# A change to a kernel

A Trainium2 kernel in Tile. Each change is traced through the code before it is run; then its result is given, and at the end why.

## The inputs

From the reference program:

~~~python
D_MODEL = 1024
BATCH = 1
SEQ = 256
DEPTH = 2
GRID_W = 64
CTX_LEN = 256
MLA_HEADS = 8
MLA_Q_LORA = 384
MLA_KV_LORA = 256
MLA_NOPE = 64
MLA_ROPE = 32
MLA_V = 64
MLA_WIDTH = MLA_HEADS * MLA_V
ROPE_BASE = 10000.0
Q_BLOCK = 128
CONV_WIDTH = 512
CONV_K = 3
RW_HEADS = 8
RW_HEAD = 64
RW_WIDTH = RW_HEADS * RW_HEAD
RW_DECAY_LORA = 64
RW_ICLR_LORA = 64
RW_GATE_LORA = 128
RW_GN_EPS = 64e-5
RW_IN = 3 * RW_WIDTH + 2 * RW_DECAY_LORA + 2 * RW_ICLR_LORA + RW_GATE_LORA
N_BRANCH = 3
IN_SPLITS = (MLA_Q_LORA, MLA_KV_LORA, MLA_ROPE, CONV_WIDTH, CONV_WIDTH, CONV_WIDTH, RW_IN, N_BRANCH * D_MODEL)
D_IN = MLA_Q_LORA + MLA_KV_LORA + MLA_ROPE + 3 * CONV_WIDTH + RW_IN + N_BRANCH * D_MODEL
D_FF = -(-(8 * D_MODEL) // (3 * 256)) * 256
LN_EPS = 1e-5
RMS_EPS = 1e-6
kernel_name = "hybrid_mla_conv_rwkv7_dit_prefix"
F32 = jnp.float32
~~~

The reference program's inputs, by name, type and shape:

~~~text
x: float32 [1, 256, 1024]
c: float32 [1, 1024]
ctx: float32 [1, 256, 1024]
c_ctx: float32 [1024]
mod_w: float32 [2, 1024, 6144]
mod_b: float32 [2, 6144]
w_in: float32 [2, 1024, 7200]
q_norm: float32 [2, 384]
w_uq: float32 [2, 384, 768]
kv_norm: float32 [2, 256]
w_ukv: float32 [2, 256, 1024]
w_o_attn: float32 [2, 512, 1024]
conv_w: float32 [2, 3, 512]
w_o_conv: float32 [2, 512, 1024]
rw_mu: float32 [2, 1920]
rw_w0: float32 [2, 2, 512]
rw_w_up: float32 [2, 2, 64, 512]
rw_a0: float32 [2, 2, 512]
rw_a_up: float32 [2, 2, 64, 512]
rw_g_up: float32 [2, 128, 512]
rw_k_k: float32 [2, 512]
rw_k_a: float32 [2, 512]
rw_r_k: float32 [2, 512]
rw_gn_g: float32 [2, 512]
rw_gn_b: float32 [2, 512]
w_o_rwkv: float32 [2, 512, 1024]
w_out: float32 [2, 1024, 1024]
ln1_g: float32 [2, 1024]
ln1_b: float32 [2, 1024]
ffn_w13: float32 [2, 1024, 5632]
ffn_w2: float32 [2, 2816, 1024]
ln2_g: float32 [2, 1024]
ln2_b: float32 [2, 1024]
~~~

## The kernel

This version passes the check below. Parts that the changes do not touch are left out, as marked.

~~~python
from contextlib import ExitStack, contextmanager
import numpy as np
import concourse.bass as bass
import concourse.tile as tile
from concourse import mybir
from concourse._compat import with_exitstack
F32 = mybir.dt.float32
F32R = mybir.dt.float32r
ACTF = mybir.ActivationFunctionType
ALU = mybir.AluOpType
AX = mybir.AxisListType
PSUM = bass.MemoryType.PSUM
DRAM = bass.MemoryType.DRAM
D = 1024
T = 512
HT = 256
NL = 2
DFF = 2816
KF = DFF // 128
HEADS = 8
C = 64
CEXP = float(np.exp(-0.5))
ALPHA = float((2.0 * NL) ** 0.25)
LN_EPS = 1e-5
RMS_EPS = 1e-6
GN_EPS = 64e-5
SM_SCALE = float(96.0 ** -0.5)
_VEC = [("q_norm", 3), ("kv_norm", 2), ("conv_w", 12), ("rw_mu", 15), ("rw_w0", 8), ("rw_a0", 8), ("rw_k_k", 4),
        ("rw_k_a", 4), ("rw_r_k", 4), ("rw_gn_g", 4), ("rw_gn_b", 4), ("mod_b", 48), ("ln1_g", 8), ("ln1_b", 8),
        ("ln2_g", 8), ("ln2_b", 8)]
VOFF = {}
_o = 0
for _n, _c in _VEC:
    VOFF[_n] = _o
    _o += _c
NV = _o
M_CQ, M_CKV, M_KR, M_RW, M_CH, M_CB, M_CC, M_GT = 0, 3, 5, 6, 21, 25, 29, 33
R_WD, R_AD, R_K, R_R, R_V, R_GD = 0, 1, 2, 6, 10, 14
NM_IN = 57
M_START = 4
N_EARLY = (24, 24)
N_CONV = (2, 1)
BC = 4
X_AT = 0
N_FFN = 10
N_LN1 = (2, 7)
LATE_AT = (2, 4, 6, 8)
MG = 2
CP = 6
CONV_AT = (20, 4)
WO_EARLY = (2, 0)
MODS = ((((0, 2), (0, 3), (0, 4), (0, 5), (1, 0)), ((1, 1), (1, 2))), (((1, 3), (1, 4)), ((1, 5),)))
FLUSH = (30, 30)
DV = 0
ZS = 0
UB = 1
U3 = (1, 0)
VB = 1
END_D = 832
SHARE = ((3, 3, 0), (3, 5, 0))
@with_exitstack
def body(ctx: ExitStack, tc: tile.TileContext, A: dict, out: bass.AP, dbg=None, upto=None):
    nc = tc.nc
    pe, act, dve, pool, sp = nc.tensor, nc.scalar, nc.vector, nc.gpsimd, nc.sync
    cst = ctx.enter_context(tc.tile_pool(name="cst", bufs=1))
    ring = ctx.enter_context(tc.tile_pool(name="ring", bufs=3))
    xmp = ctx.enter_context(tc.tile_pool(name="xmp", bufs=1))
    psg = ctx.enter_context(tc.tile_pool(name="psg", bufs=2, space=PSUM))
    psp = [None]
    drp = ctx.enter_context(tc.tile_pool(name="drp", bufs=1, space=DRAM))
    extra = [0, 0]
    def pg():
        if extra[0]:
            extra[1] = (extra[1] + 1) % (extra[0] + 2)
            if extra[1] < extra[0]:
                return psp[0].tile([128, 512], F32, tag="x", name="pg", bufs=extra[0])
        return psg.tile([128, 512], F32, tag="g", name="pg")
    def pr(tag, bufs=1):
        return psp[0].tile([128, 512], F32, tag=tag, name="p_" + tag, bufs=bufs)
    @contextmanager
    def banks(name, lent=0):
        with tc.tile_pool(name=name, bufs=1, space=PSUM, reuse_waits="tile") as p:
            psp[0] = p
            extra[0] = lent
            yield
            psp[0] = None
            extra[0] = 0
    def ct(name, shape, dt=F32):
        return cst.tile(shape, dt, name=name, tag=name)
    def tap(name, ap):
        if dbg is not None and name in dbg:
            sp.dma_start(out=dbg[name], in_=ap)
    ident = ct("ident", [128, 128])
    ones = ct("ones", [128, 128])
    bones = ct("bones", [128, 128])
    mask = ct("mask", [128, 320])
    sel = ct("sel", [128, 128])
    sv = ct("sv", [128, NL, NV])
    mhalf = ct("mhalf", [128, 1])
    cvec = ct("cvec", [128, 8, 2])
    cs = ct("cs", [128, CP + 256])
    pick = ct("pick", [128, 8])
    ebias = ct("ebias", [128, 2])
    ssq = ct("ssq", [128, 5, 4])
    rsd = ct("rsd", [128, 8])
    modT = [ct(f"modT{l}", [128, 6, 8, 2]) for l in range(NL)]
    hv = [ct(f"hv{l}", [128, 24]) for l in range(NL)]
    modA = ct("modA", [128, 8, 2])
    modB = ct("modB", [128, 8, 2])
    sp.dma_start(out=cvec, in_=A["cvec"])
    sp.dma_start(out=ident, in_=A["ident"])
    sp.dma_start(out=sv, in_=A["sv"])
    pool.memset(mhalf, -0.5)
    pool.memset(cs, 0.0)
    pool.memset(ebias[:, 0:1], -0.5 * CEXP)
    pool.memset(ebias[:, 1:2], 0.5 * CEXP)
    act.activation(out=cs[:, CP:].rearrange("p (k c) -> p k c", c=32)[:, :, 0:2], in_=cvec, func=ACTF.Silu)
    def col(l, name, i=0):
        o = VOFF[name] + i
        return sv[:, l, o:o + 1]
    for l in range(NL):
        w0 = VOFF["rw_w0"]
        dve.tensor_scalar(out=hv[l][:, 0:16], in0=sv[:, l, w0:w0 + 16], scalar1=0.5, scalar2=None, op0=ALU.mult)
        ka = VOFF["rw_k_a"]
        dve.tensor_scalar(out=hv[l][:, 16:20], in0=sv[:, l, ka:ka + 4], scalar1=0.5, scalar2=None, op0=ALU.mult)
        dve.tensor_scalar(out=hv[l][:, 20:24], in0=sv[:, l, ka:ka + 4], scalar1=-0.5, scalar2=1.0, op0=ALU.mult,
                          op1=ALU.add)
    def dt_(name, shape):
        return drp.tile(shape, F32, name=name, tag=name)
    feat_d = [[dt_(f"feat{l}_{m}", [128, T]) for m in range(15)] for l in range(NL)]
    gate_d = [[dt_(f"gate{l}_{m}", [128, T]) for m in range(24)] for l in range(NL)]
    cq_d = [[dt_(f"cq{l}_{m}", [128, T]) for m in range(6)] for l in range(NL)]
    vtm_d = [dt_(f"vtm{l}", [T, 512]) for l in range(NL)]
    tm_d = [[dt_(f"tm{h}_{z}", [4, 128, 512]) for z in range(2)] for h in range(2)]
    yf_d = [[dt_(f"yf{l}_{h}", [128, 4 * HT]) for h in range(2)] for l in range(NL)]
    br_d = [[[dt_(f"br{l}_{b}_{h}", [128, T]) for h in range(4)] for b in range(3)] for l in range(NL)]
    res_d = [[dt_(f"res{s}_{t}", [128, D]) for t in range(4)] for s in range(3)]
    modr_d = [dt_(f"modr{l}", [6, 2, D]) for l in range(NL)]
    cnt, share = [0], [3]
    def wload(src, shape, pl=None, tag=None, nb=None, to=None):
        w, n = shape[-1], int(np.prod(shape[1:]))
        raw = ring.tile([128, 1024], F32, tag="raw", name="raw", bufs=3)
        sp.dma_start(out=raw[:, :n].rearrange("p (a b) -> p a b", b=w), in_=src)
        his, los = [], []
        for i, o in enumerate(range(0, n, 512)):
            m = min(512, n - o)
            if to:
                hi, lo = (t[:, o:o + m] for t in to)
            else:
                p = pl or ring
                hi = p.tile([128, 512], F32R, tag=tag or "hi", name="hi", bufs=nb or 4)[:, 0:m]
                lo = p.tile([128, 512], F32R, tag=tag or "lo", name="lo", bufs=nb or 4)[:, 0:m]
            r = raw[:, o:o + m]
            cnt[0] += 1
            e = pool if share[0] and cnt[0] % share[0] == 0 else dve
            act.copy(out=hi, in_=r)
            e.tensor_tensor(out=lo, in0=r, in1=hi.bitcast(F32), op=ALU.subtract)
            his.append(hi)
            los.append(lo)
        def part(ts):
            return lambda k: ts[k * w // 512][:, k * w % 512:k * w % 512 + w]
        return part(his), part(los)
    def mm3(ps, wh, wl, xh, xl, first, last):
        pe.matmul(ps, wh, xh, start=first, stop=False, skip_group_check=True)
        pe.matmul(ps, wh, xl, start=False, stop=False, skip_group_check=True)
        pe.matmul(ps, wl, xh, start=False, stop=last, skip_group_check=True)
    def split(src, hi, lo, scale=None):
        if scale is None:
            act.copy(out=hi, in_=src)
            dve.tensor_tensor(out=lo, in0=src, in1=hi.bitcast(F32), op=ALU.subtract)
        else:
            act.mul(out=hi, in_=src, mul=scale)
            dve.scalar_tensor_tensor(out=lo, in0=src, scalar=scale, in1=hi.bitcast(F32), op0=ALU.mult,
                                     op1=ALU.subtract)
    def mod(ps, l, i, kk, j, pl=None):
        raw = (pl or ring).tile([128, 8, 128], F32, tag="raw", name="raw", bufs=8 if pl else 3)
        sp.dma_start(out=raw, in_=A["modw"][l, 8 * i + kk])
        for k in range(8):
            o = CP + 32 * k - 2 * j
            pe.matmul(ps[32 * (k % 4):32 * (k % 4) + 32, 0:128], cs[:, o:o + 32], raw[:, k],
                      start=(j == 0 and k < 4), stop=(k >= 4), skip_group_check=True)
    def mod_out(ps, n):
        row = cst.tile([128, 128], F32, tag="modrow", name="modrow", bufs=1)
        act.copy(out=row, in_=ps[:, 0:128])
        pe.matmul(ps[:, 128:128 + 2 * n], row, pick[:, 0:2 * n], start=True, stop=True)
        return ps[:, 128:128 + 2 * n].rearrange("p (j z) -> p j z", z=2)
    def mod_bias(l, i, k0, n):
        b = VOFF["mod_b"] + 8 * i + k0
        return sv[:, l, b:b + n].unsqueeze(2).to_broadcast([128, n, 2])
    def mod_rows(l, i, bank=None):
        pt = (bank or pg)()
        pe.transpose(pt[0:16, 0:128], modT[l][:, i].rearrange("p a z -> p (a z)"), ident)
        row = cst.tile([128, 128], F32, tag="modrow", name="modrow", bufs=1)[0:16]
        act.copy(out=row, in_=pt[0:16, 0:128])
        sp.dma_start(out=modr_d[l][i].rearrange("z (a p) -> a z p", p=128), in_=row)
    def mod_list(todo, bank=None):
        for l, i in todo:
            for k0 in range(0, 8, MG):
                ps = []
                for j in range(MG):
                    def f(l=l, i=i, k0=k0, j=j, ps=ps):
                        if j == 0:
                            ps.append((bank or pg)())
                        mod(ps[0], l, i, k0 + j, j)
                        if j == MG - 1:
                            dve.tensor_tensor(out=modT[l][:, i, k0:k0 + MG], in0=mod_out(ps[0], MG),
                                              in1=mod_bias(l, i, k0, MG), op=ALU.add)
                    yield f
            if i in (2, 5):
                yield lambda l=l, i=i: mod_rows(l, i, bank)
    def mod_cols(l, sub):
        sh, sc = modT[l][:, 3 * sub], modT[l][:, 3 * sub + 1]
        dve.tensor_scalar(out=modA, in0=sc, scalar1=1.0, scalar2=None, op0=ALU.add)
        ll, nm = (l, "ln1") if sub else (l - 1, "ln2")
        g = sv[:, ll, VOFF[nm + "_g"]:VOFF[nm + "_g"] + 8].unsqueeze(2).to_broadcast([128, 8, 2])
        b = sv[:, ll, VOFF[nm + "_b"]:VOFF[nm + "_b"] + 8].unsqueeze(2).to_broadcast([128, 8, 2])
        dve.tensor_tensor(out=modB, in0=modA, in1=b, op=ALU.mult)
        dve.tensor_tensor(out=modB, in0=modB, in1=sh, op=ALU.add)
        dve.tensor_tensor(out=modA, in0=modA, in1=g, op=ALU.mult)
    def to_fm(src, tt, h, xf, dst):
        z = 0 if tt < 2 else 1
        pt = pr("f", 6)
        ks = slice(4 * h, 4 * h + 4)
        for k in range(4):
            pe.transpose(pt[:, k * 128:(k + 1) * 128], src[:, (4 * h + k) * 128:(4 * h + k + 1) * 128], ident)
        for k in range(4):
            kk = 4 * h + k
# ... lines 228 to 234 left out
    def new_xm():
        return (xmp.tile([128, 8, T], F32R, tag="xh", name="xh"), xmp.tile([128, 8, T], F32R, tag="xl", name="xl"))
    def pow_mhalf(out_, in_, n):
        e = mhalf[0:out_.shape[0]]
        for _ in out_.shape[2:]:
            e = e.unsqueeze(2)
        e = e.to_broadcast(list(out_.shape))
        pool.tensor_tensor(out=out_, in0=in_, in1=e, op=ALU.pow)
    def bcast_rows(src, stg):
        t = stg.tile([128, D], F32, tag="bc", name="bc", bufs=BC)
        act.dma_start(out=t, in_=src.partition_broadcast(128))
        return t
    def residual(z, acc, gz, xr, stg):
        st = stg.tile([128, 2, 6], F32, tag="st", name="st", bufs=2)
# ... lines 249 to 253 left out
        mv = stg.tile([128, 2], F32, tag="mv", name="mv", bufs=2)
        dve.bn_aggr(out=mv, in_=st)
        rs = stg.tile([128, 3], F32, tag="rs", name="rs", bufs=2)
# ... lines 257 to 259 left out
    def post(l, sub, accs, stg, dst, res_in, res_out):
# ... lines 261 to 265 left out
        def res_load(tt):
            xrs[tt] = stg.tile([128, D], F32, tag="xr", name="xr", bufs=2)
            sp.dma_start(out=xrs[tt], in_=res_in(tt))
# ... lines 269 to 277 left out
        def end(tt):
# ... lines 279 to 281 left out
            zt = stg.tile([128, D], F32, tag="zt", name="zt", bufs=2)
            mv, rs = residual(zt, accs[tt], gz[1], xr, stg)
            xo = stg.tile([128, D], F32, tag="xfo", name="xo", bufs=2)
            s = slice(END_D, D)
            dve.tensor_scalar(out=rs[:, 2:3], in0=mv[:, 0:1], scalar1=rs[:, 1:2], scalar2=-1.0, op0=ALU.mult,
                              op1=ALU.mult)
            act.activation(out=xo[:, s], in_=zt[:, s], func=ACTF.Identity, scale=rs[:, 1:2], bias=rs[:, 2:3])
            pool.tensor_tensor(out=xo[:, s], in0=xo[:, s], in1=gb[:, s], op=ALU.mult)
            pool.tensor_tensor(out=xo[:, s], in0=xo[:, s], in1=bb[:, s], op=ALU.add)
            act.dma_start(out=res_out(tt)[:, s], in_=xo[:, s])
            for s in (slice(0, END_D // 2), slice(END_D // 2, END_D)):
                dve.scalar_tensor_tensor(out=xo[:, s], in0=zt[:, s], scalar=mv[:, 0:1], in1=gb[:, s], op0=ALU.subtract,
                                         op1=ALU.mult)
                dve.scalar_tensor_tensor(out=xo[:, s], in0=xo[:, s], scalar=rs[:, 1:2], in1=bb[:, s], op0=ALU.mult,
                                         op1=ALU.add)
                sp.dma_start(out=res_out(tt)[:, s], in_=xo[:, s])
        def one(tt):
# ... lines 299 to 304 left out
            zt = stg.tile([128, D], F32, tag="zt", name="zt", bufs=2)
            mv, rs = residual(zt, accs[tt], gz[z], xr, stg)
            xf = stg.tile([128, 8, 128], F32, tag="xfo", name="xf", bufs=2)
            for h in range(2):
                s = slice(h * 512, (h + 1) * 512)
                dve.tensor_scalar(out=zt[:, s], in0=zt[:, s], scalar1=mv[:, 0:1], scalar2=rs[:, 1:2], op0=ALU.subtract,
                                  op1=ALU.mult)
                to_fm(zt, tt, h, xf, dst)
            xo = stg.tile([128, D], F32, tag="xfo", name="xo", bufs=2)
            pool.tensor_tensor(out=xo, in0=zt, in1=gb, op=ALU.mult)
            pool.tensor_tensor(out=xo, in0=xo, in1=bb, op=ALU.add)
            if res_out(tt) is not None:
                sp.dma_start(out=res_out(tt), in_=xo)
        return end if last else one
    def gemm_in(l, m, xh, xl, c0, c1):
        wh, wl = wload(A["win"][l, m], [128, 8, 128])
        ps = pg()
        for k in range(8):
            mm3(ps[:, c0:c1], wh(k), wl(k), xh[:, k, c0:c1], xl[:, k, c0:c1], k == 0, k == 7)
        return ps
    def seg(a):
        return a.rearrange("p (s t) -> p s t", t=HT)
    def layer(l, xh=None, xl=None, pre=()):
# ... lines 328 to 333 left out
        def mod_step(n=1):
            for _ in range(n):
                f = next(mods, None)
                if f:
                    f()
        mix = ExitStack()
        with ExitStack() as rws:
            cp = rws.enter_context(tc.tile_pool(name=f"cv{l}", reuse_waits="tile", bufs=4, side="right"))
            def stage(name):
                return cp.tile([128, 2, HT + 2], F32, tag="sg", name=name)
            def rt(name, shape, dt=F32, bufs=1):
                return rp.tile(shape, dt, tag=name, name=name, bufs=bufs)
            def feature(m, ps):
                lat_only = last and (R_R <= m < R_V or m == R_GD)
                a = 1 if lat_only else 0
                pp = stage("pp")
                (dve if DV and l and m < R_K + 4 else pool).memset(pp[:, a:2, 0:HT + 2:HT + 1], 0.0)
                act.copy(out=pp[:, a:2, 1:HT + 1], in_=seg(ps)[:, a:2])
                nb = stage("nb")
                n_ = nb[:, a:2, 0:HT]
                pool.tensor_tensor(out=n_, in0=pp[:, a:2, 0:HT], in1=pp[:, a:2, 2:HT + 2], op=ALU.add)
                dve.scalar_tensor_tensor(out=n_, in0=n_, scalar=0.5, in1=pp[:, a:2, 1:HT + 1], op0=ALU.mult,
                                         op1=ALU.subtract)
                dve.scalar_tensor_tensor(out=n_, in0=n_, scalar=col(l, "rw_mu", m), in1=pp[:, a:2, 1:HT + 1],
                                         op0=ALU.mult, op1=ALU.add)
                if m in (R_WD, R_GD):
                    act.activation(out=n_, in_=n_, func=ACTF.Tanh, scale=1.0 if m == R_WD else 0.5)
                if m == R_GD:
                    dve.tensor_scalar(out=n_, in0=n_, scalar1=0.5, scalar2=0.5, op0=ALU.mult, op1=ALU.add)
                sp.dma_start(out=seg(feat_d[l][m])[:, a:2], in_=n_)
                if last and R_K <= m < R_K + 4:
                    norms(l, rt, n_, stage("k2")[:, :, 0:HT], m - R_K, nst)
                if last and R_V <= m < R_GD:
                    by_token(m, n_, stage("vo").rearrange("p s t -> p (s t)")[:, 0:T])
            def by_token(m, v, o):
                pt = pr(f"c{m % 2}")
                for tt in range(4):
                    pe.transpose(pt[:, tt * 128:(tt + 1) * 128], v[:, tt // 2, (tt % 2) * 128:(tt % 2 + 1) * 128], ident)
                act.copy(out=o, in_=pt)
                c = slice((m - R_V) * 128, (m - R_V + 1) * 128)
                sp.dma_start(out=vtm_d[l][:, c].rearrange("(a p) c -> p a c", p=128),
                             in_=o.rearrange("p (a c) -> p a c", c=128))
            m0, nst = 0, {}
            if l == 0:
                xh, xl = start(feature)
                m0 = M_START
            rp = rws.enter_context(tc.tile_pool(name=f"rw{l}", reuse_waits="tile", bufs=1))
            for n, w, bufs in (("kf", HT, 2), ("kk", HT, 2), ("rr", HT, 2), ("tw", HT, 2), ("ta", HT, 2), ("di", HT, 2),
                               ("bp", HT, 2), ("FM", 512, 2), ("fd", HT, 1), ("fi", HT, 1),
                               ("lw", HT, 1 if U3[l] else 2), ("iv", 256, 1)) + ((("tms", 512, 2),) if last else (("pad", 2560, 1),)):
                rt(n, [128, w], bufs=bufs)
            if U3[l]:
                rt("wa", [128, 4 * HT], F32R)
                rt("uhl", [128, 512], F32R, UB)
            else:
                rt("twd", [128, HT])
                rt("ad", [128, HT])
            mix.enter_context(banks(f"psm{l}", 0 if last else 1))
            late_f = [R_R, R_R + 1, R_R + 2, R_R + 3, R_GD] if last else []
            def feat_gemm(m):
                feature(m, pre[m - R_K] if 0 <= m - R_K < len(pre) else gemm_in(l, M_RW + m, xh, xl, HT if m in late_f else 0, T))
# ... lines 395 to 407 left out
            S = [None, None]
# ... lines 409 to 423 left out
            for i in range(6):
                a = s0 if i < 3 else 0
                ps = gemm_in(l, M_CQ + i, xh, xl, a * HT, T)
                t = stage("cqs")
                act.copy(out=t[:, a:2, 0:HT], in_=seg(ps)[:, a:2])
                sp.dma_start(out=seg(cq_d[l][i])[:, a:2], in_=t[:, a:2, 0:HT])
                if i < 5:
                    sq = stage("sqs")
                    act.activation(out=sq[:, a:2, 0:HT], in_=t[:, a:2, 0:HT], func=ACTF.Square)
                    pst = pg()
                    for tt in range(2 * a, 4):
                        pe.matmul(pst[:, tt:tt + 1], sq[:, tt // 2, (tt % 2) * 128:(tt % 2 + 1) * 128], ones[:, 0:1],
                                  start=(tt == 2 * a), stop=True, skip_group_check=True)
                    act.copy(out=ssq[:, i, 2 * a:4], in_=pst[:, 2 * a:4])
            o = q0 // 128
            for i, c, n in ((0, 0, 384), (3, 4, 256)):
                k = o if i == 0 else 0
                r = rsd[:, c + k:c + 4]
                dve.tensor_tensor(out=r, in0=ssq[:, i, k:4], in1=ssq[:, i + 1, k:4], op=ALU.add)
                if i == 0:
                    dve.tensor_tensor(out=r, in0=r, in1=ssq[:, 2, k:4], op=ALU.add)
                dve.tensor_scalar(out=r, in0=r, scalar1=1.0 / n, scalar2=RMS_EPS, op0=ALU.mult, op1=ALU.add)
            pow_mhalf(rsd[:, o:8], rsd[:, o:8], 8 - o)
            def gate(i):
                ps = gemm_in(l, M_GT + i, xh, xl, q0, T)
                gt = stage("gt")
                act.activation(out=gt[:, s0:2, 0:HT], in_=seg(ps)[:, s0:2], func=ACTF.Tanh, scale=0.5)
                sp.dma_start(out=seg(gate_d[l][i])[:, s0:2], in_=gt[:, s0:2, 0:HT])
            def conv(i):
                ps = gemm_in(l, M_CH + i, xh, xl, q0, T)
                hs = stage("hs")
                h_ = hs[:, s0:2, 0:HT]
                act.copy(out=h_, in_=seg(ps)[:, s0:2])
                ps = gemm_in(l, M_CC + i, xh, xl, q0, T)
                u = stage("u")
                pool.memset(u[:, s0:2, 0:HT + 2:HT + 1], 0.0)
                dve.tensor_tensor(out=u[:, s0:2, 1:HT + 1], in0=seg(ps)[:, s0:2], in1=h_, op=ALU.mult)
                act.mul(out=h_, in_=u[:, s0:2, 0:HT], mul=col(l, "conv_w", i))
                for j in (1, 2):
                    dve.scalar_tensor_tensor(out=h_, in0=u[:, s0:2, j:HT + j], scalar=col(l, "conv_w", 4 * j + i),
                                             in1=h_, op0=ALU.mult, op1=ALU.add)
                mod_step(N_CONV[l])
                ps = gemm_in(l, M_CB + i, xh, xl, q0, T)
# ... lines 467 to 486 left out
        gp = mid.enter_context(tc.tile_pool(name=f"mg{l}", reuse_waits="tile", bufs=1, side="right"))
        brt = [[gp.tile([128, 2, T], F32R, tag="bra", name="bra", bufs=4) for h in range(4)] if b == 0 else None
               for b in range(3)]
        acc, mg = [], {}
        def branch(b):
            if not acc:
                acc.extend(gp.tile([128, T], F32, tag="acc", name="acc", bufs=8) for m in range(8))
            if b:
                brt[b] = []
                for h in range(4):
                    t = gp.tile([128, T], F32, tag="gts", name="brs", bufs=3)
                    sp.dma_start(out=t[:, q0:T], in_=br_d[l][b][h][:, q0:T])
                    hl = gp.tile([128, 2, T], F32R, tag="br", name="br", bufs=4)
# ... lines 500 to 503 left out
        def merge(bi, b, m2):
            br = brt[b]
            wh, wl = wload(A["wo"][l, b, m2], [128, 4, 256])
            for j in range(2):
                m = 2 * m2 + j
                gt = gp.tile([128, T], F32, tag="gts", name="gts", bufs=3)
# ... lines 510 to 520 left out
        def early(n):
            for m2 in range(n):
                if m2 == 0:
                    branch(1)
                merge(0, 1, m2)
        with tc.tile_pool(name=f"att{l}", reuse_waits="tile", bufs=1) as ap:
            def at(name, shape, dt=F32, bufs=1):
                return ap.tile(shape, dt, tag=name, name=name, bufs=bufs)
            def t2(name, tag="t2", bufs=5):
                return ap.tile([128, T], F32, tag=tag, name=name, bufs=bufs)
# ... lines 531 to 559 left out
            qT = xmp.tile([128, HEADS, T], F32, tag="xh", name="qT")[0:96]
            kT = xmp.tile([128, HEADS, T], F32, tag="xl", name="kT")[0:96]
            def rotate(dst, ps, lat_only):
                if not lat_only:
                    act.copy(out=dst[64:96, 0:HT], in_=ps[64:96, 0:HT])
                t1 = at("rot", [128, HT])
                dve.tensor_tensor(out=t1[64:96], in0=ps[96:128, HT:T], in1=rope[96:128], op=ALU.mult)
                dve.tensor_tensor(out=dst[64:96, HT:T], in0=ps[64:96, HT:T], in1=rope[64:96], op=ALU.mult)
                pool.tensor_tensor(out=dst[64:96, HT:T], in0=dst[64:96, HT:T], in1=t1[64:96], op=ALU.add)
# ... lines 569 to 626 left out
        s4p = ff.enter_context(tc.tile_pool(name=f"s4{l}", reuse_waits="tile", bufs=16))
        def s4(name, shape, dt=F32):
            return s4p.tile(shape, dt, tag="s4", name=name)
# ... lines 630 to 636 left out
        for k in range(8):
            raw = ring.tile([128, 1024], F32, tag="raw", name="raw", bufs=3)
# ... lines 639 to 645 left out
        with ff, tc.tile_pool(name=f"ff{l}", reuse_waits="tile", bufs=1) as fp, banks(f"psf{l}"):
            x2 = [fp.tile([128, 8, T], F32R, tag=t, name=t, bufs=1) for t in ("x2h", "x2l")]
            accs = {}
            for t, w, n in (("st", 12, 2), ("mv", 2, 2), ("rs", 3, 2), ("zt", D, 2), ("xfo", D, 2), ("bc", D, BC), ("xr", D, 2)):
                fp.tile([128, w], F32, tag=t, name=t, bufs=n)
            def pf():
                return pr("f", 6)
            def res1(tt):
                return A["xall"][tt * 128:(tt + 1) * 128] if l == 0 else res_d[1][tt]
            def x2_out(tt, part):
                return x2[part][:, :, tt * 128:(tt + 1) * 128]
# ... lines 657 to 671 left out
            def wout(tt):
                t_ = slice(tt * 128, (tt + 1) * 128)
                bk = pg if tt == tts[0] else pf
                accs[tt] = [bk(), bk()]
                for h in range(2):
                    for k in range(8):
                        mm3(accs[tt][h], mgh[:, k, t_], mgl[:, k, t_], wo[h][k][:, 0], wo[h][k][:, 1], k == 0, k == 7)
# ... lines 679 to 684 left out
            for m in range(KF):
# ... lines 686 to 692 left out
                su = fp.tile([128, T], F32, tag="xr", name="su", bufs=2)
                act.activation(out=su[:, q0:T], in_=pw[0][:, q0:T], func=ACTF.Silu)
                dve.tensor_tensor(out=su[:, q0:T], in0=su[:, q0:T], in1=pw[1][:, q0:T], op=ALU.mult)
                if m < 8:
# ... lines 697 to 705 left out
            late = [fp.tile([128, 4, 1024], F32R, tag=t, name="late", bufs=1) for t in ("x2h", "x2l")]
            G = 5
            ws = {}
            def ffn2(tt, k, hs=(0, 1)):
                t_ = slice(tt * 128, (tt + 1) * 128)
                for h in hs:
                    s = slice(h * 512, (h + 1) * 512)
                    mm3(accs[tt][h], hh[k][0][:, t_], hh[k][1][:, t_], ws[k][0](h), ws[k][1](h), k == 0,
                        k == KF - 1)
            def w2load(k):
                j = k - (KF - 4)
                ws[k] = wload(A["ffn_w2"][l, k * 128:(k + 1) * 128].rearrange("p (h c) -> p h c", h=2), [128, 2, 512],
                              to=(late[0][:, j], late[1][:, j]) if j >= 0 else None)
# ... lines 719 to 727 left out
            def w2(tt):
                for hs in ((0,), (1,)):
                    for k in range(KF - G, KF):
                        ffn2(tt, k, hs)
# ... lines 732 to 736 left out
            def nx_out(tt, part):
                return nxt[part][:, :, tt * 128:(tt + 1) * 128]
# ... lines 739 to 742 left out
    def norms(l, rt, k_, sq, hp, st):
        act.activation(out=sq, in_=k_, func=ACTF.Square, scale=col(l, "rw_k_k", hp))
        if hp == 0:
            st["sum"] = pr("y")
            st["rn"] = rt("FM", [128, 4, 128], bufs=2).rearrange("p t (h e) -> p t h e", e=32)
            st["rn8"] = rt("rn8", [128, 4, 4, 2])
            pool.memset(st["rn"], 0.0)
        p = st["sum"][:, 0:32].rearrange("p (t h e) -> p t h e", t=4, e=2)
        for t in range(4):
            pe.matmul(p[:, t, hp], sq[:, t // 2, (t % 2) * 128:(t % 2 + 1) * 128], bones[:, 0:128:64],
                      start=(hp == 0 and t == 0), stop=True, skip_group_check=True)
        r = st["rn8"][:, :, hp]
        dve.tensor_scalar(out=r, in0=p[:, :, hp], scalar1=1e-24, scalar2=None, op0=ALU.max)
        pow_mhalf(st["rn"][:, :, hp, 0:2], r, 8)
    def norms_t(rn, rt):
        prt = pr("y")
        for t in range(4):
            pe.transpose(prt[:, t * 128:(t + 1) * 128], rn[:, t].rearrange("p h e -> p (h e)"), ident)
        rnT = rt("rnT", [128, T])
        dve.tensor_copy(out=rnT, in_=prt)
        return rnT
    def rwkv_half(l, half, last, rt, S, rnT):
        read = not (last and half == 0)
        h0 = half * HT
        ncol = 128 if read else 64
        fd = feat_d[l]
        def fload(m, name, bufs):
            t = rt(name, [128, HT], bufs=bufs)
            sp.dma_start(out=t, in_=fd[m][:, h0:h0 + HT])
            return t
        if U3[l]:
            wa = rt("wa", [128, 2, 2, HT], F32R)
            for i, m in enumerate((R_WD, R_AD)):
                split(fload(m, "tw", 2), wa[:, i, 0], wa[:, i, 1])
        else:
            wa = [fload(R_WD, "twd", 1), fload(R_AD, "ad", 1)]
        sfx = "" if read else "a"
        AR = [rt(f"AR{z}{sfx}", [128, 2, 4, 4, ncol]) for z in range(2)]
        LB = rt(f"LB{sfx}", [128, 2, 4, 4, ncol])
        if not last:
            TM = [rt(f"TM{z}", [128, 4, 4, 128]) for z in range(2)]
        PC = rt("PC", [128, 2, 4, 4], bufs=2)
        first = rt("fd", [128, HT])
        firsti = rt("fi", [128, HT])
        pool.memset(first, 0.0)
        pool.memset(firsti, 3.0e38)
        def v4(a):
            return a.rearrange("p (j t) -> p j t", t=C)
        kks = {}
        def stage1(hp, z):
            if z == 0:
                kf = fload(R_K + hp, "kf", 2)
                pb = pr("u" if last else "c1")
                pe.matmul(pb[:, 0:HT], sel[32 * hp:32 * hp + 2], rnT[32 * hp:32 * hp + 2, h0:h0 + HT], start=True, stop=True)
                kk = rt("kk", [128, HT], bufs=2)
                dve.scalar_tensor_tensor(out=kk, in0=kf, scalar=col(l, "rw_k_k", hp), in1=pb[:, 0:HT], op0=ALU.mult,
                                         op1=ALU.mult)
                up = rt("lw", [128, 2, 128], bufs=1 if U3[l] else 2)
# ... lines 801 to 803 left out
                if U3[l]:
                    uhl = rt("uhl", [128, 2, 2, 128], F32R, UB)
                    act.copy(out=uhl[:, 0], in_=up)
                    pool.tensor_tensor(out=uhl[:, 1], in0=up, in1=uhl[:, 0].bitcast(F32), op=ALU.subtract)
                    up = uhl
                kks[hp] = (kf, kk, fload(R_R + hp, "rr", 2) if read else None, up)
            kf, kk, rr, up = kks[hp]
            rv = (lambda a: a) if z == 0 else (lambda a: a[:, ::-1])
            zz = slice(64 * z, 64 * z + 64)
            pu = pr("u" if last else f"c{z}")
            for i in range(2):
                o = pu[:, i * HT:(i + 1) * HT]
                if U3[l]:
                    mm3(o, up[zz, 0, i], up[zz, 1, i], wa[zz, i, 0], wa[zz, i, 1], True, True)
                else:
                    pe.matmul(o, up[zz, i], wa[i][zz], start=True, stop=True)
            tw = rt("tw", [128, HT], bufs=2)
            act.activation(out=tw, in_=rv(pu[:, 0:HT]), func=ACTF.Tanh, scale=0.5,
                           bias=hv[l][:, 4 * z + hp:4 * z + hp + 1])
            ta = rt("ta", [128, HT], bufs=2)
            act.activation(out=ta, in_=rv(pu[:, HT:T]), func=ACTF.Tanh, scale=0.5,
                           bias=hv[l][:, 8 + 4 * z + hp:8 + 4 * z + hp + 1])
            di = rt("di", [128, HT], bufs=2)
            act.activation(out=di, in_=tw, func=ACTF.Exp, scale=0.5 * CEXP, bias=ebias[:, 1:2])
            act.activation(out=tw, in_=tw, func=ACTF.Exp, scale=-0.5 * CEXP, bias=ebias[:, 0:1])
            pool.tensor_copy(out=first[:, 0:HT:C], in_=tw[:, 0:HT:C])
            pool.tensor_copy(out=firsti[:, 0:HT:C], in_=di[:, 0:HT:C])
            P, Pi = tw, di
            dve.tensor_tensor_scan(out=P, data0=tw, data1=first, initial=1.0, op0=ALU.mult, op1=ALU.max)
            dve.tensor_tensor_scan(out=Pi, data0=di, data1=firsti, initial=1.0, op0=ALU.mult, op1=ALU.min)
            pool.tensor_copy(out=PC[:, z, :, hp], in_=P[:, C - 1:HT:C])
            bp = rt("bp", [128, HT], bufs=2)
            dve.scalar_tensor_tensor(out=bp, in0=ta, scalar=1.0, in1=rv(kk), op0=ALU.add, op1=ALU.mult)
            act.activation(out=ta, in_=ta, func=ACTF.Identity, scale=hv[l][:, 16 + hp:17 + hp],
                           bias=hv[l][:, 20 + hp:21 + hp])
            pool.tensor_tensor(out=ta, in0=ta, in1=rv(kf), op=ALU.mult)
            return P, Pi, bp, ta, rv(kk), rr
        def stage2(hp, z, P, Pi, bp, ta, kkr, rr):
            FM = rt("FM", [128, 4, 128], bufs=2)
            for e in range(2):
                r = slice(64 * e, 64 * e + 64)
                b0, k0 = (0, 64) if e == 0 else (64, 0)
                P4 = v4(P[r])
                dve.scalar_tensor_tensor(out=FM[r, :, b0:b0 + 64], in0=v4(bp[r]), scalar=0.5, in1=v4(Pi[r]),
                                         op0=ALU.mult, op1=ALU.mult)
                rc = (lambda a: v4(a)) if z == 0 else (lambda a: v4(a)[:, :, ::-1])
                pool.tensor_tensor(out=FM[r, :, k0:k0 + 64], in0=rc(ta[r]), in1=rc(Pi[r]), op=ALU.mult)
                al = AR[z][r, e, hp]
                dve.tensor_tensor(out=al[:, :, 1:64], in0=v4(kkr[r])[:, :, 1:64], in1=P4[:, :, 0:63], op=ALU.mult)
                act.copy(out=al[:, :, 0:1], in_=v4(kkr[r])[:, :, 0:1])
                if read:
                    if z == 0:
                        pool.tensor_tensor(out=al[:, :, 64:128], in0=v4(rr[r]), in1=P4, op=ALU.mult)
                    else:
                        pool.tensor_tensor(out=al[:, :, 64:128], in0=v4(rr[r])[:, ::-1, :], in1=P4[:, :, ::-1],
                                           op=ALU.mult)
            for e in range(2):
                r = slice(64 * e, 64 * e + 64)
                o = slice(64 - 64 * e, 128 - 64 * e)
                ps = pr("G", 2)
                for j in range(4):
                    pe.matmul(ps[:, j * 128:j * 128 + ncol], FM[r, j], AR[z][r, e, hp, j, 0:ncol], start=True, stop=True)
                p4 = ps.rearrange("p (j t) -> p j t", t=128)
                act.copy(out=LB[64 * e:64 * e + 32, z, hp, :, 0:64], in_=p4[64 * e:64 * e + 32, :, 0:64])
                ro = slice(64 * e + 32, 64 * e + 64)
                act.copy(out=LB[ro, z, hp, :, 0:32], in_=p4[ro, :, 32:64])
                if read:
                    dve.tensor_tensor(out=LB[r, z, hp, :, 64:128], in0=p4[r, :, 64:128],
                                      in1=mask[r, 64 + 192 * z:128 + 192 * z].unsqueeze(1).to_broadcast([64, 4, 64]), op=ALU.mult)
                dve.tensor_tensor(out=AR[z][o, e, hp, :, 0:ncol], in0=p4[o, :, 0:ncol],
                                  in1=mask[o, 128 * z:128 * z + ncol].unsqueeze(1).to_broadcast([64, 4, ncol]), op=ALU.mult)
            ps = pr("G", 2) if last else pr("y")
            for j in range(4):
                pe.transpose(ps[:, j * 128:(j + 1) * 128], FM[:, j], ident)
            tm = rt("tms", [128, 4, 128], bufs=2) if last else TM[z][:, hp]
            act.copy(out=tm, in_=ps.rearrange("p (j t) -> p j t", t=128))
            if last:
                sp.dma_start(out=tm_d[half][z][:, :, hp * 128:(hp + 1) * 128].rearrange("j p t -> p j t"), in_=tm)
        units = [(hp, z) for hp in range(4) for z in range(2)]
        nxt = stage1(*units[0])
        for n, u in enumerate(units):
            cur = nxt
            if n + 1 < len(units):
# ... lines 887 to 895 left out
        for j in range(31):
# ... lines 897 to 899 left out
            dve.tensor_tensor(out=tv, in0=Gd[:, j + 1:32, j:j + 1].to_broadcast([128, n, w]),
                              in1=Ti[:, j:j + 1, 0:w].to_broadcast([128, n, w]), op=ALU.mult)
            dve.tensor_tensor(out=Ti[:, j + 1:32, 0:w], in0=Ti[:, j + 1:32, 0:w], in1=tv, op=ALU.subtract)
        Tn = rt("sq", [128, 32, 32], bufs=2)
        dve.transpose(out=Tn.rearrange("t c s -> t s c"), in_=Ti.rearrange("c t s -> c s t"))
        dve.transpose(out=LBv[:, :, 0:32].rearrange("s c t -> s t c"), in_=Ti)
        for e in range(2):
            ro = slice(64 * e + 32, 64 * e + 64)
            act.copy(out=LBv[ro, :, 32:64], in_=LBv[ro, :, 0:32])
            pool.memset(LBv[ro, :, 0:32], 0.0)
        Y1 = rt("sq", [128, 32, 32], bufs=2)
        for g in range(2):
            ps = pr("y") if last else pr("G", 2)
            pv = ps.rearrange("p (c s) -> p c s", s=32)
            for i in range(16):
                for e in range(2):
                    r, o = 64 * e, 64 * e + 32
                    c = 16 * g + i
                    pe.matmul(pv[o:o + 32, i], LBv[r:r + 32, c, 32:64], Tn[r:r + 32, c], start=True, stop=True,
                              tile_position=(r, o))
            for e in range(2):
                o = 64 * e + 32
                act.copy(out=Y1[o:o + 32, 16 * g:16 * g + 16], in_=pv[o:o + 32])
        for g in range(2):
            ps = pr("y") if last else pr("G", 2)
            pv = ps.rearrange("p (c s) -> p c s", s=32)
            for i in range(16):
                for e in range(2):
                    r, o = 64 * e, 64 * e + 32
                    c = 16 * g + i
                    pe.matmul(pv[r:r + 32, i], Y1[o:o + 32, c], LBv[o:o + 32, c, 32:64], start=True, stop=True,
                              tile_position=(o, r))
            for e in range(2):
                r = 64 * e
                act.mul(out=LBv[r:r + 32, 16 * g:16 * g + 16, 32:64], in_=pv[r:r + 32], mul=-1.0)
        if l == 0:
            tap(f"AR0{half}", AR[0])
            tap(f"AR1{half}", AR[1])
            tap(f"LB{half}", LB)
        SVt = [[None] * 5, [None] * 5]
# ... lines 940 to 956 left out
        for j in range(4):
            for z in range(2):
# ... lines 959 to 961 left out
                if j == 0:
                    for r, e in ((slice(0, 64), 0), (slice(64, 128), 1)):
                        if half or not ZS:
                            pool.tensor_copy(out=sv_[r, e], in_=S[z][r])
# ... lines 966 to 969 left out
                for hp in range(4):
                    for e in range(2):
                        pe.matmul(p3[64 * e:64 * e + 64, hp], AR[z][:, e, hp, j, 0:64], sv_[:, e, hp], start=True,
                                  stop=True)
                Zs = rt("Zs", [128, 256], bufs=2).rearrange("p (h t) -> p h t", t=C)
                act.copy(out=Zs, in_=p3)
# ... lines 976 to 1020 left out
        fd = feat_d[l]
        def fload(m, name, bufs):
            t = at(name, [128, HT], bufs=bufs)
            sp.dma_start(out=t, in_=fd[m][:, h0:h0 + HT])
            return t
# ... lines 1026 to 1055 left out
        for hp in range(4):
# ... lines 1057 to 1069 left out
    def start(feature):
        xh, xl = new_xm()
        with tc.tile_pool(name="ini", bufs=1, reuse_waits="tile") as ip, banks("psi"):
            xts = []
            def x_load(h):
                xt = ip.tile([128, 4, 512], F32, tag="x0", name="x0", bufs=2)
                (sp if h else act).dma_start(out=xt, in_=A["xall"].rearrange("(t p) c -> p t c", p=128)[:, :, h * 512:(h + 1) * 512])
                xts.append(xt)
# ... lines 1078 to 1080 left out
            for k in range(8):
# ... lines 1082 to 1091 left out
                xf = ip.tile([128, T], F32, tag="xf", name="xf", bufs=3)
# ... lines 1093 to 1115 left out
def pack(inputs):
    f = {k: np.asarray(v) for k, v in inputs.items()}
    A = {}
# ... lines 1119 to 1142 left out
    mu = f["rw_mu"]
    mu = np.concatenate([mu[:, 1536:1792], mu[:, 512:1024], mu[:, 0:512], mu[:, 1024:1536], mu[:, 1792:]], -1)
    vec = dict(f, rw_mu=mu)
    sv = np.concatenate([vec[n].reshape(NL, -1) for n, _ in _VEC], -1)
# ... lines 1147 to 1154 left out
    A["mask"] = np.tile(mk, (2, 1)).astype(np.float32)
# ... lines 1156 to 1159 left out
    A["pick"] = np.tile(np.eye(32, 8), (4, 1)).astype(np.float32)
# ... lines 1161 to 1166 left out
def kernel(**inputs):
# ... lines 1168 to 1173 left out
    for name, a in pack(inputs).items():
        arrays[f"in_{name}_dram"] = a
        A[name] = nc.dram_tensor(f"in_{name}_dram", a.shape, _mybir.dt.from_np(a.dtype), kind="ExternalInput").ap()
    o = nc.dram_tensor("out_0_dram", (HT, D), F32, kind="ExternalOutput").ap()
# ... lines 1178 to 1182 left out
~~~

## The check

Each version is built for the chip and then run in the instruction-level simulator with its race detector on. The run must end, and the outputs must be finite and agree with the reference within bounds. A version can fail by a data race, a semaphore race, a deadlock, NaN or inf, wrong values, a read of memory that it has not written, or a refusal by the build. The simulator fills memory that was never written with NaN and refuses most reads of bytes that still belong to an earlier tile. Tile gives a tile its slot at its first write; tiles of one tag take their slots in the order in which the code first writes them, while other ready work may be reordered; a deadlock over slots is found when the kernel is built.

## Change 1, to the kernel above

~~~diff
--- before.py
+++ after.py
@@ -100,7 +100,6 @@
     cvec = ct("cvec", [128, 8, 2])
     cs = ct("cs", [128, CP + 256])
     pick = ct("pick", [128, 8])
-    ebias = ct("ebias", [128, 2])
     ssq = ct("ssq", [128, 5, 4])
     rsd = ct("rsd", [128, 8])
     modT = [ct(f"modT{l}", [128, 6, 8, 2]) for l in range(NL)]
@@ -112,19 +111,21 @@
     sp.dma_start(out=sv, in_=A["sv"])
     pool.memset(mhalf, -0.5)
     pool.memset(cs, 0.0)
-    pool.memset(ebias[:, 0:1], -0.5 * CEXP)
-    pool.memset(ebias[:, 1:2], 0.5 * CEXP)
     act.activation(out=cs[:, CP:].rearrange("p (k c) -> p k c", c=32)[:, :, 0:2], in_=cvec, func=ACTF.Silu)
     def col(l, name, i=0):
         o = VOFF[name] + i
         return sv[:, l, o:o + 1]
     for l in range(NL):
         w0 = VOFF["rw_w0"]
-        dve.tensor_scalar(out=hv[l][:, 0:16], in0=sv[:, l, w0:w0 + 16], scalar1=0.5, scalar2=None, op0=ALU.mult)
+        dve.tensor_scalar(out=sv[:, l, w0:w0 + 16], in0=sv[:, l, w0:w0 + 16], scalar1=0.5, scalar2=None, op0=ALU.mult)
         ka = VOFF["rw_k_a"]
-        dve.tensor_scalar(out=hv[l][:, 16:20], in0=sv[:, l, ka:ka + 4], scalar1=0.5, scalar2=None, op0=ALU.mult)
-        dve.tensor_scalar(out=hv[l][:, 20:24], in0=sv[:, l, ka:ka + 4], scalar1=-0.5, scalar2=1.0, op0=ALU.mult,
+        dve.tensor_scalar(out=hv[l][:, 0:4], in0=sv[:, l, ka:ka + 4], scalar1=-0.5, scalar2=1.0, op0=ALU.mult,
                           op1=ALU.add)
+        dve.tensor_scalar(out=sv[:, l, ka:ka + 4], in0=sv[:, l, ka:ka + 4], scalar1=0.5, scalar2=None, op0=ALU.mult)
+        mu = VOFF["rw_mu"]
+        dve.tensor_scalar(out=hv[l][:, 4:19], in0=sv[:, l, mu:mu + 15], scalar1=-1.0, scalar2=1.0, op0=ALU.mult,
+                          op1=ALU.add)
+        dve.tensor_scalar(out=sv[:, l, mu:mu + 15], in0=sv[:, l, mu:mu + 15], scalar1=0.5, scalar2=None, op0=ALU.mult)
     def dt_(name, shape):
         return drp.tile(shape, F32, name=name, tag=name)
     feat_d = [[dt_(f"feat{l}_{m}", [128, T]) for m in range(15)] for l in range(NL)]
@@ -352,8 +353,7 @@
                 nb = stage("nb")
                 n_ = nb[:, a:2, 0:HT]
                 pool.tensor_tensor(out=n_, in0=pp[:, a:2, 0:HT], in1=pp[:, a:2, 2:HT + 2], op=ALU.add)
-                dve.scalar_tensor_tensor(out=n_, in0=n_, scalar=0.5, in1=pp[:, a:2, 1:HT + 1], op0=ALU.mult,
-                                         op1=ALU.subtract)
+                act.mul(out=pp[:, a:2, 1:HT + 1], in_=pp[:, a:2, 1:HT + 1], mul=hv[l][:, 4 + m:5 + m])
                 dve.scalar_tensor_tensor(out=n_, in0=n_, scalar=col(l, "rw_mu", m), in1=pp[:, a:2, 1:HT + 1],
                                          op0=ALU.mult, op1=ALU.add)
                 if m in (R_WD, R_GD):
@@ -379,7 +379,7 @@
                 m0 = M_START
             rp = rws.enter_context(tc.tile_pool(name=f"rw{l}", reuse_waits="tile", bufs=1))
             for n, w, bufs in (("kf", HT, 2), ("kk", HT, 2), ("rr", HT, 2), ("tw", HT, 2), ("ta", HT, 2), ("di", HT, 2),
-                               ("bp", HT, 2), ("FM", 512, 2), ("fd", HT, 1), ("fi", HT, 1),
+                               ("bp", HT, 2), ("FM", 768, 2), ("fd", HT, 1),
                                ("lw", HT, 1 if U3[l] else 2), ("iv", 256, 1)) + ((("tms", 512, 2),) if last else (("pad", 2560, 1),)):
                 rt(n, [128, w], bufs=bufs)
             if U3[l]:
@@ -782,10 +782,9 @@
         if not last:
             TM = [rt(f"TM{z}", [128, 4, 4, 128]) for z in range(2)]
         PC = rt("PC", [128, 2, 4, 4], bufs=2)
-        first = rt("fd", [128, HT])
-        firsti = rt("fi", [128, HT])
-        pool.memset(first, 0.0)
-        pool.memset(firsti, 3.0e38)
+        again = rt("fd", [128, HT])
+        pool.memset(again, 1.0)
+        pool.memset(again[:, 0:HT:C], 0.0)
         def v4(a):
             return a.rearrange("p (j t) -> p j t", t=C)
         kks = {}
@@ -819,33 +818,30 @@
                     pe.matmul(o, up[zz, i], wa[i][zz], start=True, stop=True)
             tw = rt("tw", [128, HT], bufs=2)
             act.activation(out=tw, in_=rv(pu[:, 0:HT]), func=ACTF.Tanh, scale=0.5,
-                           bias=hv[l][:, 4 * z + hp:4 * z + hp + 1])
+                           bias=col(l, "rw_w0", 4 * z + hp))
             ta = rt("ta", [128, HT], bufs=2)
             act.activation(out=ta, in_=rv(pu[:, HT:T]), func=ACTF.Tanh, scale=0.5,
-                           bias=hv[l][:, 8 + 4 * z + hp:8 + 4 * z + hp + 1])
+                           bias=col(l, "rw_a0", 4 * z + hp))
+            pool.tensor_scalar(out=tw, in0=tw, scalar1=1.0, scalar2=None, op0=ALU.add)
+            dve.tensor_tensor_scan(out=tw, data0=again, data1=tw, initial=0.0, op0=ALU.mult, op1=ALU.add)
             di = rt("di", [128, HT], bufs=2)
-            act.activation(out=di, in_=tw, func=ACTF.Exp, scale=0.5 * CEXP, bias=ebias[:, 1:2])
-            act.activation(out=tw, in_=tw, func=ACTF.Exp, scale=-0.5 * CEXP, bias=ebias[:, 0:1])
-            pool.tensor_copy(out=first[:, 0:HT:C], in_=tw[:, 0:HT:C])
-            pool.tensor_copy(out=firsti[:, 0:HT:C], in_=di[:, 0:HT:C])
             P, Pi = tw, di
-            dve.tensor_tensor_scan(out=P, data0=tw, data1=first, initial=1.0, op0=ALU.mult, op1=ALU.max)
-            dve.tensor_tensor_scan(out=Pi, data0=di, data1=firsti, initial=1.0, op0=ALU.mult, op1=ALU.min)
+            act.activation(out=Pi, in_=tw, func=ACTF.Exp, scale=0.5 * CEXP)
+            act.activation(out=P, in_=tw, func=ACTF.Exp, scale=-0.5 * CEXP)
             pool.tensor_copy(out=PC[:, z, :, hp], in_=P[:, C - 1:HT:C])
             bp = rt("bp", [128, HT], bufs=2)
             dve.scalar_tensor_tensor(out=bp, in0=ta, scalar=1.0, in1=rv(kk), op0=ALU.add, op1=ALU.mult)
-            act.activation(out=ta, in_=ta, func=ACTF.Identity, scale=hv[l][:, 16 + hp:17 + hp],
-                           bias=hv[l][:, 20 + hp:21 + hp])
+            act.activation(out=ta, in_=ta, func=ACTF.Identity, scale=col(l, "rw_k_a", hp),
+                           bias=hv[l][:, hp:hp + 1])
             pool.tensor_tensor(out=ta, in0=ta, in1=rv(kf), op=ALU.mult)
             return P, Pi, bp, ta, rv(kk), rr
         def stage2(hp, z, P, Pi, bp, ta, kkr, rr):
-            FM = rt("FM", [128, 4, 128], bufs=2)
+            FM = rt("FM", [128, 4, 192], bufs=2)
+            dve.scalar_tensor_tensor(out=FM[:, :, 64:128], in0=v4(bp), scalar=0.5, in1=v4(Pi), op0=ALU.mult, op1=ALU.mult)
             for e in range(2):
                 r = slice(64 * e, 64 * e + 64)
-                b0, k0 = (0, 64) if e == 0 else (64, 0)
+                k0 = 128 if e == 0 else 0
                 P4 = v4(P[r])
-                dve.scalar_tensor_tensor(out=FM[r, :, b0:b0 + 64], in0=v4(bp[r]), scalar=0.5, in1=v4(Pi[r]),
-                                         op0=ALU.mult, op1=ALU.mult)
                 rc = (lambda a: v4(a)) if z == 0 else (lambda a: v4(a)[:, :, ::-1])
                 pool.tensor_tensor(out=FM[r, :, k0:k0 + 64], in0=rc(ta[r]), in1=rc(Pi[r]), op=ALU.mult)
                 al = AR[z][r, e, hp]
@@ -862,7 +858,7 @@
                 o = slice(64 - 64 * e, 128 - 64 * e)
                 ps = pr("G", 2)
                 for j in range(4):
-                    pe.matmul(ps[:, j * 128:j * 128 + ncol], FM[r, j], AR[z][r, e, hp, j, 0:ncol], start=True, stop=True)
+                    pe.matmul(ps[:, j * 128:j * 128 + ncol], FM[r, j, 64 - 64 * e:192 - 64 * e], AR[z][r, e, hp, j, 0:ncol], start=True, stop=True)
                 p4 = ps.rearrange("p (j t) -> p j t", t=128)
                 act.copy(out=LB[64 * e:64 * e + 32, z, hp, :, 0:64], in_=p4[64 * e:64 * e + 32, :, 0:64])
                 ro = slice(64 * e + 32, 64 * e + 64)
@@ -874,7 +870,9 @@
                                   in1=mask[o, 128 * z:128 * z + ncol].unsqueeze(1).to_broadcast([64, 4, ncol]), op=ALU.mult)
             ps = pr("G", 2) if last else pr("y")
             for j in range(4):
-                pe.transpose(ps[:, j * 128:(j + 1) * 128], FM[:, j], ident)
+                for e in range(2):
+                    r = slice(64 * e, 64 * e + 64)
+                    pe.transpose(ps[:, j * 128 + 64 * e:j * 128 + 64 * e + 64], FM[r, j, 64 - 64 * e:192 - 64 * e], ident[r, r])
             tm = rt("tms", [128, 4, 128], bufs=2) if last else TM[z][:, hp]
             act.copy(out=tm, in_=ps.rearrange("p (j t) -> p j t", t=128))
             if last:
~~~

### Trace

1. Hunks in order.
- The `ebias` tile and its two memsets are removed.
- The constants loop halves `sv` in place for w0/a0, k_a and mu. `hv[l]` now holds 1−0.5·k_a in columns 0:4 and 1−mu in columns 4:19.
- `feature`: an in-place `act.mul` on `pp` replaces one DVE op.
- Pool `rw{l}`: `FM` grows 512→768 columns with 2 bufs, and tag `fi` is dropped.
- `first`/`firsti` are replaced by `again` (tag `fd`).
- `stage1`: biases come from `sv`, and one additive scan plus two Exp replace two multiplicative scans.
- `stage2`: `FM` is [128,4,192], and one DVE op fills columns 64:128.
- The G matmuls take a 128-column window of `FM`.
- Each 128-partition transpose becomes two 64-partition transposes into the same PSUM tile.

2. Constants. VOFF: q_norm 0, kv_norm 3, conv_w 5, rw_mu 17, rw_w0 32, rw_a0 40, rw_k_k 48, rw_k_a 52. `w0:w0+16` is 32:48, exactly w0 and a0, as in the old `hv[:,0:16]`. The `hv[l][:,0:4]` op reads k_a before the line that halves it, and `hv[l][:,4:19]` reads mu before it is halved. Tile tracks these write-after-read pairs on `sv`. Each halving runs once per layer, and each op is exactly in place. Column 18 fits in the 24 of `hv`. Whether left-out lines read these `sv` columns or old `hv` columns cannot be seen.

3. `feature`. The old value was n = mu·(0.5(prev+next) − cur) + cur = 0.5mu·(prev+next) + (1−mu)·cur. The new code forms prev+next on pool, scales `pp[:, a:2, 1:HT+1]` by `hv[:,4+m]` = 1−mu, then computes `n_*col(rw_mu) + pp` with mu halved. The algebra matches. Could the `act.mul` overwrite `pp` before the pool add reads it? The add is traced first and reads columns 0:HT and 2:HT+2, which overlap the write, so Tile adds the wait. For m=14 the column is 18:19. A [128,1] pointer `mul` from SBUF is a per-partition scale, which the Trainium skill's ScalarE page allows.

4. Decay. The old per-element factor was exp(−0.5C·tw − 0.5C) = exp(−0.5C(tw+1)). Its running product restarted every 64 columns: at a chunk start, state·d ≤ d, so `max` with `first` gave d. The new scan is state = again·state + (tw+1). At t=0 it gives 0·0 + x0, at t=63 the sum of 64 terms, at t=64 0·state + x64, and at t=192 another restart. So P = exp(−0.5C·sum) is the same product. The sum is at most 128, so the exponent is at most 0.3033·128 = 38.8 and Pi ≤ 7e16, finite in fp32. `Pi` is computed from `tw` before `P` overwrites `tw`. `again` is fully written by the memset of 1.0, then the strided zeros follow on the same partitions. Both scan inputs start at partition 0. The removed copies into `first` take only their own waits with them. No fault here.

5. `ta` affine: scale `col(rw_k_a)` = 0.5k_a and bias `hv[:,hp]` = 1−0.5k_a equal the old columns 16+hp and 20+hp.

6. Space. `FM` adds 2×256×4 = 2048 B per partition, `fi` frees 1024 B, and `ebias` goes. The net growth is about 1 KiB, and the total cannot be formed from the printed lines. `norms` takes a 512-column tile of tag `FM`, which fits the larger slot.

7. `FM` layout. For e=0 (partitions 0:64), b is at 64:128 and k at 128:192. The window is 64:192 = [b|k], as before. For e=1 (partitions 64:128), k is at 0:64 and b at 64:128. The window is 0:128 = [k|b], also as before. The unwritten corners, `FM[0:64,:,0:64]` and `FM[64:128,:,128:192]`, lie outside both windows, so no unwritten read occurs. The G matmuls still allocate `ps = pr("G", 2)` inside the e loop, so each row half has its own PSUM tile.

8. Transpose values. The input is [64 partitions, 128], the output [128, 64], with `ident[r, r]` starting on the same partition as the data. For j=0, e=0 writes columns 0:64 and e=1 writes 64:128. For j=3 they write 384:448 and 448:512. Old output column p of block j was source partition p, and the new column 64e+p' is source partition 64e+p'. All 512 columns are written before `act.copy(out=tm, ...)`. Nothing accumulates, so the clearing of written-bits does not matter. The values agree.

9. Transpose banks. `ps = pr("G", 2) if last else pr("y")` is one [128,512] fp32 tile, which is one 2 KiB bank, allocated outside both loops. The eight writes alternate: (j0,e0) rows 0:64, (j0,e1) rows 64:128, (j1,e0) rows 0:64, through (j3,e1). Every write covers PSUM partitions 0:128, so all four quadrants.
- Are these different row tiles? The Trainium skill's TensorE page says the row position comes from the partition where the operands start, here 0 and 64, and that matmuls in distinct row groups run concurrently, a few ns apart.
- Is the shared bank allowed? The Trainium skill's PSUM page says different row tiles may not access one bank at once and software must synchronise them. It reports a collision in one bank × quadrant even at disjoint columns, with error 1004 from 4 fp32 columns; these writes have 64.
- Does anything order them? Tile gives two TensorE instructions queue order only. The columns are disjoint, so no data dependency exists, and all inputs are ready together because the G matmuls have already waited on `FM`. No instruction lies between consecutive transposes.

The old code used all 128 rows per transpose, a single row tile. The conflict is new.

10. Does the `tile_position=(r, o)` code contradict step 9? There, e=0 has rows 0:32 writing partitions 32:64 and e=1 has rows 64:96 writing partitions 96:128. The second loop writes 0:32 and 64:96. Those pairs share a bank but never a quadrant. `p3[64*e:64*e+64, hp]` uses all 128 rows. `pr(f"c{z}")` separates z=0 from z=1 in the non-last layer, and one `pb` serves one `sel` matmul. The new transposes differ, because two row tiles write the same quadrants back to back.

11. Weighing. Steps 2 to 8 show equal arithmetic, no unwritten read and no new slot cycle. The build could refuse on about 1 KiB of growth, which is possible but unshown. The fault of step 9 is structural and recurs in every `stage2`, first at l=0, half 0, hp=0, z=0, between (j0,e0) and (j0,e1) in bank `y`. The forecast is a PSUM bank conflict reported as a race, and a pass only if the detector treats PE queue order as sufficient.

Verdict before the run: it fails with a data race (chance of passing: 22 in 100).

### Result

The version failed with a data race.

~~~text
PsumBankConflict: PSUM bank conflict (core 0): PE WRITE(p_y_1380) and the earlier PE WRITE(p_y_1380) both use PSUM bank 3, partitions 0-31, and nothing orders them: the earlier instruction is PE instruction #579 and engine PE is only synchronized with PE instructions through #574. PSUM collision: two Tensor Engine matmuls from different row tiles (stationary operands at SBUF partitions 0 and 64, tiling mode 64x128) write the same PSUM bank quadrant (partitions 0-127 and 0-127) without ordering. The PE array runs different row tiles of one tiling mode concurrently; on trn2 this is NRT error 1004 (PSUM_COLLISION) at 4 or more fp32 columns per matmul and silently wrong sums at 1-2 columns.
Prior Instruction I-1381 :  PE Matmult wait:S[Pool_49]>=61 out=[dt.float32@p_y_1380_set:[[512, 128], [1, 64]]] in=[dt.float32@ident_69_set:[[128, 64], [1, 64]], dt.float32@FM_1352_set+64:[[768, 64], [1, 128]]] start_tensor_calc=True stop_tensor_calc=True is_transpose=True tile_size=(64, 128) tile_position=(0, 0) 
Current Instruction I-1382 :  PE Matmult wait:S[Pool_49]>=65 out=[dt.float32@p_y_1380_set+64:[[512, 128], [1, 64]]] in=[dt.float32@ident_69_set+8256:[[128, 64], [1, 64]], dt.float32@FM_1352_set+49152:[[768, 64], [1, 128]]] start_tensor_calc=True stop_tensor_calc=True is_transpose=True tile_size=(64, 128) tile_position=(64, 0) 
~~~

## Trying a fix

Step 9 found this fault: I-1381 and I-1382 are its (j0,e0) and (j0,e1) transposes, at row tiles (0, 0) and (64, 0), sharing bank 3 through p_y_1380. PE instruction #579 is unsynchronized because PE waits only reach #574. Each half needs its own PSUM tile.

~~~diff
--- before.py
+++ after.py
@@ -869,11 +869,11 @@
                 dve.tensor_tensor(out=AR[z][o, e, hp, :, 0:ncol], in0=p4[o, :, 0:ncol],
                                   in1=mask[o, 128 * z:128 * z + ncol].unsqueeze(1).to_broadcast([64, 4, ncol]), op=ALU.mult)
-            ps = pr("G", 2) if last else pr("y")
-            for j in range(4):
-                for e in range(2):
-                    r = slice(64 * e, 64 * e + 64)
-                    pe.transpose(ps[:, j * 128 + 64 * e:j * 128 + 64 * e + 64], FM[r, j, 64 - 64 * e:192 - 64 * e], ident[r, r])
             tm = rt("tms", [128, 4, 128], bufs=2) if last else TM[z][:, hp]
-            act.copy(out=tm, in_=ps.rearrange("p (j t) -> p j t", t=128))
+            for e in range(2):
+                r = slice(64 * e, 64 * e + 64)
+                ps = pr("G", 2)
+                for j in range(4):
+                    pe.transpose(ps[:, j * 64:j * 64 + 64], FM[r, j, 64 - 64 * e:192 - 64 * e], ident[r, r])
+                act.copy(out=tm[:, :, r], in_=ps[:, 0:256].rearrange("p (j t) -> p j t", t=64))
             if last:
                 sp.dma_start(out=tm_d[half][z][:, :, hp * 128:(hp + 1) * 128].rearrange("j p t -> p j t"), in_=tm)
~~~

Each bank now receives transposes from one row tile, and a G slot is rewritten only after its readers. The two copies cover all 128 columns of tm. No bank is added, since G already has two buffers. The remaining risks are left-out readers of the altered sv or hv columns and left-out G tiles that stay open; neither shows in the printed lines, so a pass is favoured. Chance of passing: 84 in 100.

The patched version passed the check.

The run confirms that separate tiles per `e` remove the race, and it clears the altered `sv` and `hv` columns in the simulator; no chip ran it. The patch cures the fault and keeps the whole layout of the change. It gives up the separate `y` bank when not `last` and adds a copy per `stage2`. "Each half needs its own PSUM tile" is too strong: a wait between the halves would also order them. The forecast's open `G` tiles were a guess at left-out lines.

## Why change 1 failed

The deciding rule stands in the message and on the Trainium skill's page "PSUM — Partial Sum Buffer": writes from different row tiles of one tiling mode into one bank × quadrant must be ordered by software. Before the change each transpose used all 128 rows, so there was one row tile and queue order was enough. A chip would be harmed too (not run): that page reports error 1004 from 4 fp32 columns, and these writes have 64.

The trace in hindsight. Step 9 decided it, with the right cause, tile and pair. One clause there is false: "all inputs are ready together because the G matmuls have already waited on `FM`". The two transposes carry waits of their own, on different counts of Pool's semaphore, though neither orders TensorE against itself. The message does not name half, hp or z, so "half 0, hp=0, z=0" stays likely. Step 11 left open whether the build takes the growth and whether the detector accepts queue order: the build took it, and the detector does not accept it here. The patched version keeps the edits of steps 2 to 7, left-out readers of `sv` and `hv` included, and passes with them together. No second fault appeared.

To carry over. When a change splits a 128-partition matmul or transpose into pieces whose operands start at different partitions, check whether the pieces write the same quadrants of one PSUM tile. Disjoint columns and TensorE queue order do not separate row tiles of one tiling mode.
